# A change to a kernel

A Trainium2 kernel in raw Bass. Each change is traced through the code before it is run; then its result is given, and at the end why.

## The inputs

From the reference program:

~~~python
D_MODEL = 1024
BATCH = 1
SEQ = 512
DEPTH = 2
DEC_BATCH = 8
DEC_SEQ = 4
PAST_LEN = 4096
PAGE_SIZE = 128
HEAD_DIM = 64
N_HEADS = D_MODEL // HEAD_DIM
N_KV_HEADS_A = 4
WINDOW_A = 128
DILATED_GROUPS = ((128, 1), (512, 4), (2048, 16))
N_GROUPS_B = len(DILATED_GROUPS)
BLOCK = 128
NUM_BUCKETS = 32
MAX_DISTANCE = 2048
D_FF = ((8 * D_MODEL // 3 + 127) // 128) * 128
ALPHA = (2 * DEPTH) ** 0.25
BETA = (8 * DEPTH) ** -0.25
LN_EPS = 1e-5
NEG_INF = -1e30
N_LAYERS_A = (DEPTH + 1) // 2
N_LAYERS_B = DEPTH // 2
QKV_A = (N_HEADS + 2 * N_KV_HEADS_A) * HEAD_DIM
QKV_B = N_GROUPS_B * 3 * N_HEADS * HEAD_DIM
SCALE = HEAD_DIM ** -0.5
kernel_name = "hybrid_swa_sink_dilated_macaron_deepnorm_step"
_drawn_inputs = setup_inputs
def setup_inputs(seed: int = 0) -> dict:
    key = jax.random.key(seed)
    ks = jax.random.split(key, 20)
    f32 = jnp.float32
    nrm = lambda k, shape, scale: jax.random.normal(k, shape, f32) * scale
    lb_a = min(WINDOW_A, PAST_LEN)
    lb_b = [min(w, PAST_LEN) for (w, _) in DILATED_GROUPS]
    return {
        "x_prompt": nrm(ks[0], (BATCH, SEQ, D_MODEL), 1.0),
        "x_sample": nrm(ks[1], (DEC_BATCH, DEC_SEQ, D_MODEL), 1.0),
        "cache_a_kv": nrm(ks[2], (N_LAYERS_A, DEC_BATCH, lb_a, 2, N_KV_HEADS_A, HEAD_DIM), 1.0),
        "cache_b1_kv": nrm(ks[3], (N_LAYERS_B, DEC_BATCH, lb_b[0], 2, N_HEADS, HEAD_DIM), 1.0),
        "cache_b2_kv": nrm(ks[4], (N_LAYERS_B, DEC_BATCH, lb_b[1], 2, N_HEADS, HEAD_DIM), 1.0),
        "cache_b3_kv": nrm(ks[5], (N_LAYERS_B, DEC_BATCH, lb_b[2], 2, N_HEADS, HEAD_DIM), 1.0),
        "rel_bias_table": nrm(ks[6], (NUM_BUCKETS, N_HEADS), 0.3),
        "ln_gain": 1.0 + nrm(ks[7], (DEPTH, 3, D_MODEL), 0.02),
        "ln_bias": nrm(ks[8], (DEPTH, 3, D_MODEL), 0.02),
        "ffn_w_gate": nrm(ks[9], (DEPTH, 2, D_MODEL, D_FF), D_MODEL ** -0.5),
        "ffn_w_up": nrm(ks[10], (DEPTH, 2, D_MODEL, D_FF), D_MODEL ** -0.5),
        "ffn_w_down": nrm(ks[11], (DEPTH, 2, D_FF, D_MODEL), BETA * D_FF ** -0.5),
        "attn_a_w_qkv": nrm(ks[12], (N_LAYERS_A, D_MODEL, QKV_A), D_MODEL ** -0.5),
        "attn_a_w_o": nrm(ks[13], (N_LAYERS_A, N_HEADS * HEAD_DIM, D_MODEL), BETA * (N_HEADS * HEAD_DIM) ** -0.5),
        "attn_a_sinks": nrm(ks[14], (N_LAYERS_A, N_HEADS), 0.5),
        "attn_b_w_qkv": nrm(ks[15], (N_LAYERS_B, D_MODEL, QKV_B), D_MODEL ** -0.5),
        "attn_b_w_o": nrm(ks[16], (N_LAYERS_B, N_HEADS * HEAD_DIM, D_MODEL), BETA * (N_HEADS * HEAD_DIM) ** -0.5),
    }
def setup_inputs(seed=0):
    import zlib
    import numpy as np
    out = dict(_drawn_inputs(seed))
    spreads = {}
    factors = {'rel_bias_table': 2.83, 'attn_a_sinks': 8.0}
    for name, (base, spread) in spreads.items():
        noise = np.random.default_rng([zlib.crc32(name.encode()), seed]).standard_normal(out[name].shape)
        drawn = base * np.exp(spread * noise) if base else spread * noise
        out[name] = __import__('jax').numpy.asarray(drawn.astype(out[name].dtype))
    for name, factor in factors.items():
        out[name] = (out[name] * factor).astype(out[name].dtype)
    return out
~~~

## The kernel

This version passes the check below. Parts that the changes do not touch are left out, as marked.

~~~python
from contextlib import ExitStack
import numpy as np
import concourse.bass as bass
from concourse import mybir
F32 = mybir.dt.float32
F32R = mybir.dt.float32r
ALU = mybir.AluOpType
ACT = mybir.ActivationFunctionType
AX_X = mybir.AxisListType.X
P = 128
D_MODEL = 1024
KC = D_MODEL // P
SEQ = 512
NS = 8
DEC = 4
SAMPLE = NS * DEC
TOK = SEQ + SAMPLE
HALF = TOK // 2
# ... lines 19 to 22 left out
HEADS = 16
HD = 64
# ... lines 25 to 30 left out
BLK = 128
NBLK = SEQ // BLK
DILATION = (1, 4, 16)
NUM_BUCKETS = 32
MAX_DISTANCE = 2048
QKV_A = (HEADS + 2 * KV_A) * HD
RAW = 4
KV_SLOTS = 12
KEY_BANKS = 4
LINE_X, LINE_Y = 384, 256
LINES = LINE_X + 2 * LINE_Y
# ... lines 42 to 83 left out
def build(nc, t, o):
    oh_lines, oh_dec = t["c_lines"], t["c_dec"]
    ND = oh_dec.shape[1]
    N0 = BLK + DEC - 1
    with ExitStack() as ctx:
        def sem(name):
            return ctx.enter_context(nc.semaphore(name))
# ... lines 91 to 100 left out
        xh = sb("xh", [P, KC, TOK], F32R)
        xl = sb("xl", [P, KC, TOK], F32R)
# ... lines 103 to 105 left out
        ident = sb("ident", [P, P])
# ... lines 107 to 122 left out
        with ExitStack() as s:
            xin = sb("xin", [P, NBLK, D_MODEL], F32, s)
            xsin = sb("xsin", [SAMPLE, D_MODEL], F32, s)
            tab = sb("tab", [NUM_BUCKETS + 1, HEADS], F32, s)
            oh1 = sb("oh1", [NUM_BUCKETS + 1, LINES], F32, s)
            oh2 = sb("oh2", [NUM_BUCKETS + 1, ND], F32, s)
            lin1 = sb("lin1", [HEADS, LINES], F32, s)
            lin2 = sb("lin2", [HEADS, ND], F32, s)
# ... lines 131 to 152 left out
        with ExitStack() as outer:
            new_a = {"q": sb("dqTa", [P, 1, KC, SAMPLE], F32, outer), "k": sb("dkNa", [P, 1, KV_A // 2, SAMPLE], F32, outer)}
            kv_a = [sb(f"dkva{i}", [P, KV_A * HD], F32, outer) for i in range(KV_SLOTS)]
            with ExitStack() as s:
                RA = attn_first(s, "a", HEADS)
# ... lines 158 to 168 left out
        with ExitStack() as outer:
            new_b = {"q": sb("dqTb", [P, 3, KC, SAMPLE], F32, outer), "k": sb("dkNb", [P, 3, KC, SAMPLE], F32, outer)}
            with ExitStack() as s:
                RB = attn_first(s, "b", PAIRS)
                for m in ("q", "k"):
                    RB[m] = [sb(f"{m}b{i}", [P, 4, SEQ], F32, s) for i in range(2)]
                RB["v"] = [sb(f"vb{i}", [P, NBLK, SEQ], F32, s) for i in range(2)]
                RB["st"] = [sb(f"stb{i}", [P, TOK], F32, s) for i in range(3)]
                RB["o"] = [sb(f"ob{i}", [P, NBLK, SEQ], F32, s) for i in range(2)]
                RB["md"] = [sb(f"mdb{i}", [P, NBLK, 2, PAIRS], F32, s) for i in range(2)]
                RB["mo"] = [sb(f"mob{i}", [P, NBLK, 2, PAIRS], F32, s) for i in range(2)]
                RB["t"] = [sb(f"tb{i}", [P, NBLK, PAIRS], F32, s) for i in range(5)]
                RB["at"] = sb("at", [P, 4, SEQ], F32, s)
            with ExitStack() as s:
                DB = decode_regime(s, "b", 3, HEADS, None)
        RA["new"], RB["new"] = new_a, new_b
        bank = [ctx.enter_context(nc.psum_tensor(f"bank{i}", [P, 512], F32)) for i in range(8)]
        raw_in = [sem(f"raw_in{i}") for i in range(RAW)]
        wh_rdy, wl_rdy = sem("wh_rdy"), sem("wl_rdy")
        mm_done = sem("mm_done")
        acc_free = [sem(f"acc_free{i}") for i in range(2)]
        hh_rdy, hl_rdy = sem("hh_rdy"), sem("hl_rdy")
        z_add = [sem(f"z_add{i}") for i in range(2)]
        half_done, ln_root = sem("half_done"), sem("ln_root")
        c_mm, c_rdy, z_sh, z0_rdy = (sem(n) for n in ("c_mm", "c_rdy", "z_sh", "z0_rdy"))
        sq_rdy, st_read, s_add, q_add = sem("sq_rdy"), sem("st_read"), sem("s_add"), sem("q_add")
# ... lines 195 to 202 stand in the diff
        kt_out = [sem(f"kt_out{i}") for i in range(2)]
        ss_out = [sem(f"ss_out{i}") for i in range(2)]
        v_out = sem("v_out")
        sc_done, sm_done, nm_done, ex_done, pt_done, ptc_done, pv_done, oev_done = (
            sem(n) for n in ("sc_done", "sm_done", "nm_done", "ex_done", "pt_done", "ptc_done", "pv_done", "oev_done"))
        bias_ld, md_out, md_in, cmb_v, cmb_a, cmb_r, ow_rdy, sink_rdy = (
            sem(n) for n in ("bias_ld", "md_out", "md_in", "cmb_v", "cmb_a", "cmb_r", "ow_rdy", "sink_rdy"))
        ot_done, ot_a, ot_v, sp_h, sp_l = (sem(n) for n in ("ot_done", "ot_a", "ot_v", "sp_h", "sp_l"))
        d_kv = [sem(f"d_kv{i}") for i in range(KV_SLOTS)]
        d_kc = [sem("d_kc_act"), sem("d_kc_dve")]
        d_half, d_nk = sem("d_half"), sem("d_nk")
        (d_cz, d_cst, d_zero, d_prep, d_vn, d_qd, d_kt, d_sc, d_sv, d_sx, d_nm, d_ex, d_rc, d_pt, d_ptc, d_pv, d_msk, d_oc, d_dup,
         d_fin, d_ta, d_tv) = (
            sem("d_" + n) for n in ("cz", "cst", "zero", "prep", "vn", "qd", "kt", "sc", "sv", "sx", "nm", "ex", "rc", "pt", "ptc",
                                    "pv", "msk", "oc", "dup", "fin", "ta", "tv"))
        out_t, out_ca, out_cv, out_done, new_done = (sem(n) for n in ("out_t", "out_ca", "out_cv", "out_done", "new_done"))
        copy_done = [sem(f"copy_done{i}") for i in range(5)]
        class Phase:
            def __init__(self, kind, units, chunks, dmas=1, l=None, f=None, ffn=None):
                self.kind, self.units, self.chunks, self.dmas = kind, units, chunks, dmas
                self.l, self.f, self.ffn = l, f, ffn
        phases = []
# ... lines 225 to 238 left out
        up, down, qkv, wo = {}, {}, {}, {}
# ... lines 240 to 253 left out
        halves = [slice(0, HALF), slice(HALF, TOK)]
# ... lines 255 to 384 left out
        LINE_ITS = UP_ITS
        LINE_ROWS = P // LINE_ITS
# ... lines 387 to 393 left out
        for ph in phases:
# ... lines 395 to 398 left out
                st0.append(st0[-1] + 1 + len(TAIL[ph.kind]))
                add0.append(add0[-1] + first - 1)
        def sq_count(n, m, h=None):
            ev = sq_events[n]
            return sq0[n] + (ev.index((m, None)) if (m, None) in ev else ev.index((m, h))) + 1
        def st_count(n, m, h):
# ... lines 405 to 410 stand in the diff
            return x[:, FC - KC:FC, 0:P]
        block = ctx.enter_context(nc.Block())
        @block.sync
        def _(sp):
            sp.dma_start(ident[:], t["c_ident"]).then_inc(cst_ld, 16)
# ... lines 416 to 423 stand in the diff
                sp.dma_start(dst, src).then_inc(copy_done[f], 16)
            def keep_window(ffn, r0, rows):
                n = slice(2 * ffn, 2 * ffn + 2)
                for layer in range(2):
                    src = caches[layer, 0][0, n].rearrange("n r w h d -> n r (w h d)")[:, bass.ds(r0 + DEC, rows), :]
                    dst = states_s[layer, 0][0, n].rearrange("n r w h d -> n r (w h d)")[:, bass.ds(r0, rows), :]
                    sp.dma_start(dst, src).then_inc(copy_done[2 * DEPTH], 16)
            def load_unit(ph, it, j):
                sp.wait_ge(wl_rdy, it * RAW + (ph.u0 + j + 1))
                if ph.kind == "up":
                    w = t["ffn_w_gate" if j % 2 == 0 else "ffn_w_up"][ph.l, ph.f]
                    src = w.rearrange("(c p) (f n) -> p c f n", p=P, n=P)[:, :, bass.ds(it * 2 + j // 2, 1), :]
                    sp.dma_start(raw[j][:, 0:KC, :], src.rearrange("p c f n -> p c (f n)")).then_inc(raw_in[j], 16)
                elif ph.kind == "down":
                    w = t["ffn_w_down"][ph.l, ph.f].rearrange("(u c p) (m n) -> p u c m n", p=P, n=P, u=2)
                    src = w[:, j % 2, :, bass.ds(it * 2 + j // 2, 1), :]
                    sp.dma_start(raw[j][:], src.rearrange("p c m n -> p c (m n)")).then_inc(raw_in[j], 16)
                elif ph.kind == "qkv":
                    r = ph.run
                    w = t["attn_b_w_qkv"][0].rearrange("(c p) (k r j n) -> p c k r j n", p=P, r=2, j=4, n=P)
                    src = w[:, :, bass.ds(it + 3 * r.items[0][1], 1), r.rnd, j, :]
                    sp.dma_start(raw[j][:, 0:KC, :], src.rearrange("p c k n -> p c (k n)")).then_inc(raw_in[j], 16)
                elif ph.dmas == 1:
                    w = t["attn_b_w_o"][0].rearrange("(c p) (m n) -> p c m n", p=P, n=P)
                    src = w[:, :, bass.ds(it * RAW + j, 1), :]
                    sp.dma_start(raw[j][:, 0:KC, :], src.rearrange("p c m n -> p c (m n)")).then_inc(raw_in[j], 16)
                else:
                    w = t["attn_a_w_o"][0].rearrange("(g h r d) (m n) -> g h d r m n", g=2, h=2, d=HD, n=P)
                    for g in range(2):
                        for h in range(2):
                            src = w[g, h][:, :, bass.ds(it * RAW + j, 1), :].rearrange("d r m n -> d r (m n)")
                            sp.dma_start(raw[j][h * HD:(h + 1) * HD, 4 * g:4 * g + 4, :], src).then_inc(raw_in[j], 16)
            def keep(ph, it, j):
                if ph.kind == "up":
                    keep_rows(2, 2 * ph.ffn + j % 2, it * (2 * UP_ROWS) + (j // 2) * UP_ROWS, UP_ROWS, ph.ffn)
                elif ph.kind == "down" and j < 2:
                    keep_rows(1, 2 * ph.ffn + j % 2, it * B2_ROWS, B2_ROWS, ph.ffn)
                elif ph.kind == "down":
                    keep_rows(2, 2 * ph.ffn + j % 2, it * DOWN_ROWS + UP_ITS * 2 * UP_ROWS, DOWN_ROWS, ph.ffn)
            def load_units(ph, first, end=None):
                with sp.Fori(first, end or ph.units // RAW) as it:
                    for j in range(RAW):
                        load_unit(ph, it, j)
                        keep(ph, it, j)
                    if ph.kind == "up":
                        keep_window(ph.ffn, it * LINE_ROWS, LINE_ROWS)
                    if ph is up[0, 0]:
                        sp.wait_ge(line_o, 32)
                        repeat_lines(it * LINE_ROWS, LINE_ROWS)
            def load_first(ph):
                for j in range(RAW):
                    load_unit(ph, 0, j)
# ... lines 476 to 486 left out
            def load_bias(ps):
                R = ps.R
# ... lines 489 to 495 left out
                if ps is pass_a:
                    sp.wait_ge(line_x, 48 * (LINE_ITS + 1))
                    for g in range(2):
                        for h in range(2):
                            dst = R["bias"][:].rearrange("p (g r h) k -> p g h r k", g=2, h=2)[:, g, h]
                            sp.dma_start(dst, toeplitz(0, g * 8 + h * 4, 4, 2 * BLK)).then_inc(bias_ld, 16)
                            with nc.allow_non_contiguous_dma(reason="4 sinks"):
                                dst = R["sink"][:].rearrange("p (g r h) -> p g h r", g=2, h=2)[:, g, h]
                                src = t["attn_a_sinks"][0:1, g * 8 + h * 4:g * 8 + h * 4 + 4]
# ... lines 505 to 522 left out
            def repeat_lines(r0, rows):
                for l, c0 in enumerate((0, LINE_X, LINE_X + LINE_Y)):
                    W = lines_d[l].shape[2]
                    dst = lines_d[l][:, bass.ds(r0, rows), :]
                    sp.dma_start(dst, once_d[:, None, c0:c0 + W].to_broadcast([HEADS, rows, W])).then_inc(line_x, 16)
            def load_decode_constants(layer):
                D = LAYER[layer]["D"]
# ... lines 530 to 532 left out
                with nc.allow_non_contiguous_dma(reason="one value per partition"):
                    for tau in range(DEC):
# ... lines 535 to 539 left out
                        if layer:
                            src = dec_lines_d[:, N0:N0 + 2 * BLK].rearrange("h (g r) -> h g r", g=2)
                            sp.dma_start(D["bc"][rows, 1:3, :], src).then_inc(d_cst, 16)
# ... lines 543 to 554 left out
            def load_decode(layer):
                D, G = LAYER[layer]["D"], LAYER[layer]["G"]
# ... lines 557 to 560 left out
                for g in range(G):
                    sp.dma_start(D["vn"][g * SAMPLE:(g + 1) * SAMPLE, :], kv_d[layer][:, g, 1, :]).then_inc(d_vn, 16)
                load_ring(layer, KV_SLOTS, None)
            peeled = 0
            for ph in phases:
                if ph is qkv[0]:
                    load_qkv_a(ph, range(2 * RAW))
                    load_bias(pass_a)
                    load_ring(0, 0, KV_SLOTS)
                    load_qkv_a(ph, range(2 * RAW, ph.units))
                elif ph.kind == "qkv":
                    if not peeled:
                        load_first(ph)
                    last = ph.units // RAW - 1
                    load_units(ph, 1, last)
                    load_bias(pass_b[2 * ph.run.rnd + (ph.run.items[0][1] > 0)])
                    load_units(ph, last, last + 1)
                elif ph.kind == "down":
                    load_first(ph)
                    if ph.l == 0 and ph.f == 0:
                        load_norms()
                        repeat_lines(LINE_ITS * LINE_ROWS, P - LINE_ITS * LINE_ROWS)
                    if ph.l == 0:
                        load_decode_constants(ph.f)
# ... lines 585 to 590 stand in the diff
                peeled = int(ph.kind == "qkv")
                if peeled:
                    load_first(ph.next)
                if ph is qkv[0]:
                    load_decode(0)
                if ph is qkv[1, 1, 1]:
                    load_decode(1)
            for b in range(NBLK + 1):
                sp.wait_ge(out_ca, b + 1)
                sp.wait_ge(out_cv, b + 1)
                if b < NBLK:
                    sp.dma_start(o["y_prompt"][0, b * P:(b + 1) * P, :], yout[:, b, :]).then_inc(out_done, 16)
                else:
                    sp.dma_start(o["y_sample"].rearrange("n t d -> (n t) d"), yout[0:SAMPLE, NBLK, :]).then_inc(out_done, 16)
            for f in range(2 * DEPTH):
                sp.wait_ge(copy_done[f], 16 * RAW * (UP_ITS + DOWN_ITS))
# ... lines 607 to 612 left out
            sp.wait_ge(out_done, 16 * (NBLK + 1))
        @block.tensor
        def _(pe):
            def gemm(slot, ks, hi, lo, s, hs, start, stop):
                for k in ks:
# ... lines 618 to 622 left out
                    for h in hs:
                        last = pe.matmul(acc(s, h), third(hh, k) if slot == 2 else wh[slot][:, k, :], hi(k)[:, halves[h]], start=False, stop=end)
                return last
            def x_hi_(k):
                return xh[:, k, :]
            def x_lo_(k):
                return xl[:, k, :]
            def unit(ph, it, j, slot=None):
                pe.wait_ge(wl_rdy, it * RAW + (ph.u0 + j + 5))
                pe.wait_ge(acc_free[j % 2], it * 2 + (ph.t0 // 2 + j // 2 + 2))
                gemm(j % 2 if slot is None else slot, range(KC), x_hi_, x_lo_, j % 2, (0, 1), True, True).then_inc(mm_done, 1)
            def first_unit(ph, n, ks):
# ... lines 635 to 637 left out
                for k in ks:
                    pe.wait_ge(x_lo[0], KC * n + k + 1)
                    gemm(0, [k], x_hi_, x_lo_, 0, (0,), True, k == KC - 1)
            def first_units(ph, n):
                first_unit(ph, n, range(FIRST_KS, KC))
                pe.wait_ge(wl_rdy, ph.u0 + 6)
                pe.wait_ge(acc_free[1], ph.t0 // 2 + 2)
                for k in range(KC):
                    gemm(1, [k], x_hi_, x_lo_, 1, (0,), True, k == KC - 1)
                for k in range(KC):
                    pe.wait_ge(x_lo[1], KC * n + k + 1)
                    for j in range(2):
                        mm = gemm(j, [k], x_hi_, x_lo_, j, (1,), True, k == KC - 1)
                        if k == KC - 1:
                            mm.then_inc(mm_done, 1)
            def all_read(ph):
                for s in range(2):
                    pe.wait_ge(acc_free[s], (ph.t0 + ph.tiles) // 2 + 2)
            def centre(n):
                for h in range(2):
                    pe.wait_ge(z_add[h], KC * n + 1)
                    mm = pe.matmul(bank[4 + h][:, 0:HALF], ones_c[:], z[:, 0, halves[h]], start=True, stop=True)
                mm.then_inc(c_mm, 1)
            def sums(n):
                pe.wait_ge(s_add, add0[n + 1])
                for h in range(2):
                    pe.matmul(bank[4 + h][:, 0:HALF], ones[:], sil[0][:, halves[h]], start=True, stop=False)
                pe.wait_ge(q_add, add0[n + 1])
                for h in range(2):
                    mm = pe.matmul(bank[6 + h][:, 0:HALF], ones[:], sil[1][:, halves[h]], start=True, stop=False)
                mm.then_inc(st_read, 1)
            def stats(n, m, h):
# ... lines 670 to 672 left out
                pe.matmul(bank[6 + h][:, 0:HALF], ones[:], sqb[m % 2][:, halves[h]], start=False, stop=m == KC - 1).then_inc(st_read, 1)
# ... lines 674 to 678 left out
            def project_down(ph, n):
# ... lines 680 to 682 left out
                def weights_ready(i):
                    pe.wait_ge(wl_rdy, ph.u0 + i + 5)
                    pe.wait_ge(hl_rdy, FC * ph.ffn + (FC if i % 2 else FU) + 2)
# ... lines 686 to 705 left out
            def project_wo(ph, n):
# ... lines 707 to 717 left out
                for i in (6, 7):
                    pe.wait_ge(wl_rdy, ph.u0 + i + 5)
                    acc_ready(ph, n, i)
                    mm = part(i, (0,))
# ... lines 722 to 751 left out
            def attention(ps, run):
                R = ps.R
# ... lines 754 to 757 left out
                def scores(k, i, blk):
                    pe.wait_ge(sm_done, ps.u0 + k + 1)
                    for hd in range(2):
                        rows = slice(hd * HD, (hd + 1) * HD)
                        if ps.dilated:
                            cols = [(g, g * P, slice(blk * P, (blk + 1) * P), i) for g in range(2)]
                        else:
                            c0 = first_col(ps, blk)
                            cols = [(0, c0, slice((blk - 1) * P + c0, (blk + 1) * P), i // 4 if ps is pass_a else i)]
                        for g, c, keys, kt_ in cols:
                            n = keys.stop - keys.start
                            mm = pe.matmul(bank[6 * hd + k % 2][:, c:c + n], R["q"][g][rows, i, blk * P:(blk + 1) * P],
                                           R["k"][g][rows, kt_, keys], start=True, stop=True, tile_position=(hd * HD, 0))
                    mm.then_inc(sc_done, 1)
                def turn(k, i, blk):
                    pe.wait_ge(ex_done, ps.u0 + k + 1)
                    pe.wait_ge(ptc_done, ps.u0 + k + 1)
                    for hd in range(2):
                        for kb in range(first_col(ps, blk) // P, 2):
                            c = hd * 256 + kb * P
                            mm = pe.transpose(bank[4 + k % 2][:, c:c + P], R["st"][k % 3][:, c:c + P], ident[:])
                    mm.then_inc(pt_done, 1)
                def values(k, i, blk):
# ... lines 781 to 783 left out
                    for hd in range(2):
                        kbs = range(first_col(ps, blk) // P, 2)
                        for kb in kbs:
# ... lines 787 to 789 left out
                            mm = pe.matmul(bank[2 + k % 2][:, hd * P:(hd + 1) * P], R["kt"][k % 2][:, c:c + P], src,
# ... lines 791 to 797 left out
            def outputs_a():
                for b in range(NBLK):
                    pe.wait_ge(ow_rdy, b + 1)
                for p_ in range(PAIRS):
                    if p_ >= 2:
                        pe.wait_ge(ot_v, p_ - 1)
                    for b in range(NBLK):
                        mm = pe.transpose(bank[6 + p_ % 2][:, b * P:(b + 1) * P], RA["o"][0][:, b, p_ * P:(p_ + 1) * P], ident[:])
                    mm.then_inc(ot_done, 1)
            def outputs_b(r):
                pe.wait_ge(ow_rdy, NBLK + 8 * (r + 1))
                for p_ in range(4):
                    if p_ >= 2:
                        pe.wait_ge(ot_v, PAIRS + 4 * r + p_ - 1)
                    for y in range(2):
                        for b in range(NBLK):
                            mm = pe.transpose(bank[6 - 2 * (p_ % 2) + y][:, b * P:(b + 1) * P], RB["o"][y][:, b, p_ * P:(p_ + 1) * P], ident[:])
                    mm.then_inc(ot_done, 1)
            def decode(layer):
# ... lines 817 to 824 left out
                def keys_major(n, g):
                    for h in L["halves"][n, g]:
# ... lines 827 to 831 left out
                        for c in range(h.chunks):
                            src = D["kv"][x.slot][:, (h.first + c) * P:(h.first + c + 1) * P]
                            mm = pe.transpose(bank[h.bank][:, c * P:(c + 1) * P], src, ident[:])
                        mm.then_inc(d_kt, 1)
                def scores_(n, g):
# ... lines 837 to 848 left out
                    for c in range(C):
                        for tau in range(DEC):
                            kT = L["halves"][n, g][(tau if g else 0) * (C // 4 or 1)].kT
                            mm = pe.matmul(bank[4][32 * tau:32 * tau + 32, g * (P + SAMPLE):(g + 1) * (P + SAMPLE)],
# ... lines 853 to 875 left out
                def cached_values(n, g):
# ... lines 877 to 879 left out
                    for c in range(kv * HD // w):
                        for tau in range(DEC):
                            x = tiles[tau if g else 0]
                            mm = pe.matmul(bank[6 + c][32 * tau:32 * tau + 32, 0:w], D["pT"][n % 2][:, g, 32 * tau:32 * tau + 32],
                                           D["kv"][x.slot][:, c * w:(c + 1) * w], start=False, stop=g == G - 1,
                                           tile_position=(0, 32 * tau), skip_group_check=True)
                    mm.then_inc(d_pv, 1)
# ... lines 887 to 912 left out
                        if n < NS:
                            scores_(n, 2)
                pe.wait_ge(d_dup, layer + 1)
                for n in range(NS):
                    mm = pe.transpose(bank[n // 4][:, (n % 4) * P:(n % 4 + 1) * P], D["ot"][:, n * P:(n + 1) * P], ident[:])
                mm.then_inc(d_fin, 1)
# ... lines 919 to 935 stand in the diff
                if ph.kind == "up":
                    first_units(ph, n_norm)
                    for j in range(2, RAW):
                        unit(ph, 0, j, 2 if j == 2 and ph is not phases[0] else None)
                    with pe.Fori(1, ph.units // RAW) as it:
                        for j in range(RAW):
                            unit(ph, it, j)
                elif ph.kind == "down":
                    project_down(ph, n_norm)
                    n_norm += 1
                elif ph.kind == "qkv":
                    qkv_run(ph, n_norm)
                    if ph is qkv[0]:
# ... lines 949 to 967 left out
            for b in range(NBLK + 1):
# ... lines 969 to 973 left out
                for c in range(KC):
                    mm = pe.transpose(bank[2 * (b % 2) + c // 4][0:w, (c % 4) * P:(c % 4 + 1) * P], z[:, c, b * P:b * P + w], ident[:])
                mm.then_inc(out_t, 1)
# ... lines 977 to 1035 left out
        def _(act):
# ... lines 1037 to 1071 left out
            def affine(n, h, q, last):
                for c in (2 * q, 2 * q + 1):
                    act.wait_ge(ln_nrm, 16 * n + 8 * h + c + 1)
                    v = z[:, c, halves[h]]
                    act.activation(v if last else xh[:, c, halves[h]], v, ACT.Identity, bias=shift[:, n, c:c + 1]).then_inc(ln_xh, 1)
            def project(ph, n):
                down, nxt = ph.kind == "down", ph.next
                if n == 0:
                    act.wait_ge(norm_ld, 16 * 6 * DEPTH)
# ... lines 1081 to 1108 left out
                if nxt:
                    split(nxt, 1, 1, 0)
                mean_square(n, 1)
                affine(n, 0, 3, not nxt)
                root(n, 1)
                if nxt and nxt.kind == "up":
# ... lines 1115 to 1123 stand in the diff
                    if i == 0 and ph.paired:
                        pass
                    elif i + 1 < r.n:
                        split(ph, i + 1, (i + 1) % RAW, (i + 1) // RAW)
                    else:
                        split(ph.next, 0, 0, 0)
                    if i % 2 == 0:
                        stage_tile(act, act.copy, r, i)
                    if i >= 1 and (i - 1) % 2 == 1:
                        keep_tokens(act, act.copy, r, i - 1)
                    if ph is qkv[1, 1, 0] and i in (3, 6):
                        weights(i // 3)
                keep_tokens(act, act.copy, r, r.n - 1)
            def attention(ps, rn):
                R = ps.R
# ... lines 1139 to 1148 left out
                def copy(k, i, blk):
                    c0 = first_col(ps, blk)
                    act.wait_ge(pt_done, ps.u0 + k + 3)
                    act.wait_ge(pv_done, ps.u0 + k + 1)
                    v = R["kt"][k % 2][:].rearrange("p (h k) -> p h k", h=2)[:, :, c0:256]
                    act.copy(v, bank[4 + k % 2][:].rearrange("p (h k) -> p h k", h=2)[:, :, c0:256]).then_inc(ptc_done, 1)
# ... lines 1155 to 1160 left out
            def outputs_a():
                for p_ in range(PAIRS):
                    act.wait_ge(ot_done, p_ + 1)
                    act.copy(xh[:, p_, 0:SEQ], bank[6 + p_ % 2][:]).then_inc(ot_a, 1)
# ... lines 1165 to 1178 left out
            def decode(layer):
                L = LAYER[layer]
                D, G = L["D"], L["G"]
                W = G * (P + SAMPLE) + (1 if layer == 0 else 0)
                def keep_keys(n, g):
                    for h in L["halves"][n, g]:
                        if h.by == 0:
# ... lines 1186 to 1189 left out
                            act.copy(D["kT"][h.kT][:, h.first:h.first + h.chunks, 0:P], v).then_inc(d_kc[0], 1)
# ... lines 1191 to 1194 left out
                def keep_probs(n):
# ... lines 1196 to 1199 left out
                    act.copy(D["pT"][n % 2][0:G * SAMPLE, G, :], bank[5][0:G * SAMPLE, G * P:(G + 1) * P]).then_inc(d_ptc, 1)
# ... lines 1201 to 1218 left out
                for i in range(2):
                    for h in range(2):
                        dst, src = own_columns(layer, xh, i, h)
                        last = act.copy(dst, src)
                last.then_inc(d_ta, 1)
            act.wait_ge(cst_ld, 16 * 4)
# ... lines 1225 to 1236 stand in the diff
            for ph in phases:
                if ph.kind == "qkv":
                    run(ph)
                    if ph is qkv[0]:
                        attention(pass_a, ph.run)
                        weights(0)
# ... lines 1243 to 1254 left out
                elif ph.kind == "up":
# ... lines 1256 to 1259 left out
            for b in range(NBLK + 1):
                w = P if b < NBLK else SAMPLE
                act.wait_ge(out_t, b + 1)
                act.copy(yout[0:w, b, 0:512], bank[2 * (b % 2)][0:w, :]).then_inc(out_ca, 1)
        @block.vector
        def _(dve):
            steps = {"cmb": 0}
            def split(ph, i, j, it):
                dve.wait_ge(wh_rdy, i + (ph.u0 + 1))
                v = wh[j % 2][:, 0:ph.chunks, :]
                dve.tensor_tensor(wl[j % 2][:, 0:ph.chunks, :], raw[j][:, 0:ph.chunks, :], v.bitcast(F32), ALU.subtract).then_inc(wl_rdy, 1)
            def split_third(ph):
                dve.wait_ge(wh_rdy, ph.u0 + 2 + 1)
                dve.tensor_tensor(third_all(hl), raw[2][:, 0:KC, :], third_all(hh).bitcast(F32), ALU.subtract).then_inc(wl_rdy, 1)
            def read(ph, it, j):
                if ph.kind == "up" and j % 2 == 1:
                    b = j // 2
                    dve.wait_ge(mm_done, it * RAW + (ph.u0 + j + 3))
# ... lines 1278 to 1313 left out
            def low(n, h, q):
                for c in (2 * q, 2 * q + 1):
                    dve.wait_ge(ln_xh, 16 * n + 8 * h + c + 1)
                    dve.scalar_tensor_tensor(xl[:, c, halves[h]], z[:, c, halves[h]], shift[:, n, c:c + 1],
                                             xh[:, c, halves[h]].bitcast(F32), ALU.add, ALU.subtract).then_inc(x_lo[h], 1)
            def project(ph, n):
# ... lines 1320 to 1349 left out
                    low(n, 0, 3)
                for q in range(4):
                    deviate(n, 1, q)
                    scale(n, 1, q)
                    if nxt and q:
                        low(n, 1, q - 1)
                if nxt:
# ... lines 1357 to 1366 stand in the diff
                    if i == 0 and ph.paired:
                        pass
                    elif i + 1 < r.n:
                        split(ph, i + 1, (i + 1) % RAW, (i + 1) // RAW)
                    else:
                        split(ph.next, 0, 0, 0)
# ... lines 1373 to 1376 left out
                    if ph is qkv[1, 1, 0] and i in (3, 6):
                        group_weights(0, i // 3 - 1)
            def attention(ps, rn):
                R = ps.R
                dve.wait_ge(bias_ld, BIAS_LD[ps.n])
                def add_bias(k, i, blk):
# ... lines 1383 to 1385 left out
                    x = R["st"][k % 3][:, 0:SEQ].rearrange("p (h k) -> p h k", h=2)[:, :, c0:256]
# ... lines 1387 to 1397 left out
            def step(ins):
                steps["cmb"] += 1
                ins.then_inc(cmb_v, 1)
# ... lines 1401 to 1444 left out
            def decode(layer):
# ... lines 1446 to 1474 left out
                def own_heads(n):
# ... lines 1476 to 1483 left out
                    for c in range(kv * HD // w):
                        m = D["mask"][:, c * q:(c + 1) * q, None].to_broadcast([P, q, HD])
                        src = bank[6 + c][:, 0:w].rearrange("p (h d) -> p h d", d=HD)
# ... lines 1487 to 1494 left out
                for n in range(NS + 2):
# ... lines 1496 to 1507 left out
                    elif n >= 2:
# ... lines 1509 to 1515 left out
                for i in range(2):
                    for h in range(2):
                        dst, src = own_columns(layer, xl, i, h)
                        hi, _ = own_columns(layer, xh, i, h)
                        last = dve.tensor_tensor(dst, src, hi.bitcast(F32), ALU.subtract)
                last.then_inc(d_tv, 1)
            dve.memset(tab[NUM_BUCKETS:NUM_BUCKETS + 1, :], 1.0).then_inc(setup, 1)
# ... lines 1523 to 1534 stand in the diff
            for ph in phases:
                if ph.kind == "qkv":
                    run(ph)
                    if ph is qkv[0]:
                        attention(pass_a, ph.run)
                        mo = RA["mo"][0]
                        for b in range(NBLK):
# ... lines 1542 to 1559 left out
                elif ph.kind == "up":
# ... lines 1561 to 1564 left out
                    n_norm += 1
            for b in range(NBLK + 1):
                w = P if b < NBLK else SAMPLE
                dve.wait_ge(out_t, b + 1)
                dve.tensor_copy(yout[0:w, b, 512:1024], bank[2 * (b % 2) + 1][0:w, :]).then_inc(out_cv, 1)
        @block.gpsimd
        def _(pool):
# ... lines 1572 to 1577 stand in the diff
                    else:
                        pool.tensor_scalar(z[:, c, :], z[:, c, :], ALPHA, None, ALU.mult).then_inc(ln_ax, 1)
            def centre(n):
                pool.wait_ge(ln_ax, KC * (n + 1))
                pool.wait_ge(c_rdy, n + 1)
                for m in (1, 2, 0, 3, 4, 5, 6, 7):
                    ins = pool.tensor_tensor(z[:, m, :], z[:, m, :], rstd[:], ALU.subtract)
                    if m:
                        ins.then_inc(z_sh, 1)
                    else:
                        ins.then_inc(z0_rdy, 1)
# ... lines 1589 to 1600 left out
            def hidden(ph):
                with pool.Fori(0, FC // 2) as it:
                    for b in range(2):
                        pool.wait_ge(acc_free[1], it * 2 + (ph.t0 // 2 + b + 3))
                        hi = hh[:, bass.ds(it * 2 + b, 1), :].rearrange("p o n -> p (o n)")
                        lo = hl[:, bass.ds(it * 2 + b, 1), :].rearrange("p o n -> p (o n)")
                        pool.tensor_copy(hi, h32[b][:]).then_inc(hh_rdy, 1)
                        pool.wait_ge(hh_rdy, it * 2 + (FC * ph.ffn + b + 1))
                        pool.tensor_tensor(lo, h32[b][:], hi.bitcast(F32), ALU.subtract).then_inc(hl_rdy, 1)
            def store_out(r, i):
# ... lines 1611 to 1620 left out
                if kind == "k":
                    src, s_ = r.R["kt"][b][:].rearrange("p (c n) -> p c n", c=NBLK), kt_out[b]
                else:
                    src, s_ = r.R["v"][gi][:, :, p_ * P:(p_ + 1) * P], v_out
# ... lines 1625 to 1773 left out
~~~

## The check

Each version is built for the chip and then run in the instruction-level simulator with its race detector on. The run must end, and the outputs must be finite and agree with the reference within bounds. A version can fail by a data race, a semaphore race, a deadlock, NaN or inf, wrong values, a read of memory that it has not written, or a refusal by the build. The simulator fills memory that was never written with NaN and refuses most reads of bytes that still belong to an earlier tile. The race detector takes semaphore waits and drains, with what follows from them, as order. Queue order serves between TensorE's matmuls and transposes, except in the row-tile case below; on another engine it does not order a compute instruction's write after an earlier compute instruction's read, whatever the distance. It also counts as data races, when nothing orders them, two engines on one PSUM bank and 32-partition quadrant, reads included; two matmuls from different row tiles of one tiling mode into one bank and quadrant; and two Pool instructions in which different Q7 cores both read or both write the same 16 partitions, the cores being counted from each operand's start partition. A wait on an engine's compute instruction covers its earlier compute instructions. Most reads of SBUF or PSUM bytes last written under another tensor's name are refused, padding included.

## Change 1, to the kernel above

~~~diff
--- before.py
+++ after.py
@@ -195,8 +195,10 @@
         ln_msq, ln_dev, ln_rs, ln_nrm, ln_xh = (sem("ln_" + n) for n in ("msq", "dev", "rs", "nrm", "xh"))
         x_lo = [sem(f"x_lo{i}") for i in range(2)]
         ln_aff, x_hi, ln_ax = (sem(n) for n in ("ln_aff", "x_hi", "ln_ax"))
-        in_ld, cst_ld, norm_ld, setup, init_t, line_t, line_c, line_o, line_x = (
-            sem(n) for n in ("in_ld", "cst_ld", "norm_ld", "setup", "init_t", "line_t", "line_c", "line_o", "line_x"))
+        in_ld = [sem(f"in_ld{b}") for b in range(NBLK + 1)]
+        x_cp = sem("x_cp")
+        cst_ld, norm_ld, setup, init_t, line_t, line_c, line_o, line_x = (
+            sem(n) for n in ("cst_ld", "norm_ld", "setup", "init_t", "line_t", "line_c", "line_o", "line_x"))
         tr_done = sem("tr_done")
         tr_free = [sem(f"tr_free{i}") for i in range(2)]
         qk_cp = sem("qk_cp")
@@ -405,6 +407,7 @@
             ev = sq_events[n]
             return st0[n] + 2 + ev[add0[n + 1] - add0[n] + 1:].index((m, h))
         FIRST_KS = 3
+        X_BANKS = ((0, 1), (2, 3), (6, 7), (4, 5))
         def third(x, k):
             return x[:, FC - KC + k, 0:P]
         def third_all(x):
@@ -416,8 +419,9 @@
             sp.dma_start(tab[0:NUM_BUCKETS, :], t["rel_bias_table"]).then_inc(cst_ld, 16)
             sp.dma_start(oh1[:], oh_lines).then_inc(cst_ld, 16)
             sp.dma_start(oh2[:], oh_dec).then_inc(cst_ld, 16)
-            sp.dma_start(xin[:], t["x_prompt"][0].rearrange("(b p) d -> p b d", p=P)).then_inc(in_ld, 16)
-            sp.dma_start(xsin[:], t["x_sample"].rearrange("n t d -> (n t) d")).then_inc(in_ld, 16)
+            for b in range(NBLK):
+                sp.dma_start(xin[:, b, :], t["x_prompt"][0, b * P:(b + 1) * P, :]).then_inc(in_ld[b], 16)
+            sp.dma_start(xsin[:], t["x_sample"].rearrange("n t d -> (n t) d")).then_inc(in_ld[NBLK], 16)
             def keep_rows(g, n, r0, rows, f):
                 src = caches[1, g][0, n].rearrange("r w h d -> r (w h d)")[bass.ds(r0 + DEC, rows), :]
                 dst = states_s[1, g][0, n].rearrange("r w h d -> r (w h d)")[bass.ds(r0, rows), :]
@@ -585,6 +589,14 @@
                     keep_window(ph.ffn, UP_ITS * LINE_ROWS, BLK - DEC - UP_ITS * LINE_ROWS)
                     for j in range(RAW):
                         keep(ph, 0, j)
+                    load_units(ph, 1)
+                elif ph is up[0, 0]:
+                    load_first(ph)
+                    for j in range(RAW):
+                        keep(ph, 0, j)
+                    keep_window(ph.ffn, 0, LINE_ROWS)
+                    sp.wait_ge(line_o, 32)
+                    repeat_lines(0, LINE_ROWS)
                     load_units(ph, 1)
                 else:
                     load_units(ph, peeled)
@@ -919,17 +931,22 @@
                 pe.wait_ge(d_tv, layer + 1)
             pe.wait_ge(cst_ld, 16 * 4)
             pe.wait_ge(setup, 2)
-            pe.matmul(bank[0][0:HEADS, :], tab[:], oh1[:, 0:512], start=True, stop=True)
-            pe.matmul(bank[1][0:HEADS, 0:LINES - 512], tab[:], oh1[:, 512:LINES], start=True, stop=True)
-            pe.matmul(bank[2][0:HEADS, 0:ND], tab[:], oh2[:], start=True, stop=True).then_inc(line_t, 1)
-            pe.wait_ge(in_ld, 32)
-            pe.wait_ge(line_c, 1)
+            pe.matmul(bank[4][0:HEADS, :], tab[:], oh1[:, 0:512], start=True, stop=True)
+            pe.matmul(bank[5][0:HEADS, 0:LINES - 512], tab[:], oh1[:, 512:LINES], start=True, stop=True)
+            pe.matmul(bank[6][0:HEADS, 0:ND], tab[:], oh2[:], start=True, stop=True).then_inc(line_t, 1)
+            for b in range(NBLK):
+                pe.wait_ge(in_ld[b], 16)
+                if b == 2:
+                    pe.wait_ge(line_c, 1)
+                for c in range(KC):
+                    mm = pe.transpose(bank[X_BANKS[b][c // 4]][:, (c % 4) * P:(c % 4 + 1) * P], xin[:, b, c * P:(c + 1) * P], ident[:])
+                    if c % 4 == 3:
+                        mm.then_inc(init_t, 1)
+            pe.wait_ge(in_ld[NBLK], 16)
+            pe.wait_ge(x_cp, 2)
             for c in range(KC):
-                if c >= 4:
-                    pe.wait_ge(ln_aff, c - 3)
-                for b in range(NBLK):
-                    pe.transpose(bank[c % 4][:, b * P:(b + 1) * P], xin[:, b, c * P:(c + 1) * P], ident[:])
-                pe.transpose(bank[4 + c % 4][:, 0:SAMPLE], xsin[:, c * P:(c + 1) * P], ident[0:SAMPLE, 0:SAMPLE]).then_inc(init_t, 1)
+                mm = pe.transpose(bank[3][:, c * SAMPLE:(c + 1) * SAMPLE], xsin[:, c * P:(c + 1) * P], ident[0:SAMPLE, 0:SAMPLE])
+            mm.then_inc(init_t, 1)
             first_unit(phases[0], 0, range(FIRST_KS))
             n_norm = 0
             for ph in phases:
@@ -1115,9 +1132,18 @@
                     split_third(nxt)
                 for q in range(4):
                     affine(n, 1, q, not nxt)
-            def high(k, c):
-                act.wait_ge(ln_aff, KC * k + c + 1)
-                act.copy(xh[:, c, :], z[:, c, :]).then_inc(x_hi, 1)
+            def first_x(b):
+                cols, src = slice(b * P, (b + 1) * P), bank[X_BANKS[b][0]][:].rearrange("p (c n) -> p c n", n=P)
+                act.wait_ge(init_t, 2 * b + 1)
+                act.copy(z[:, 0:4, cols], src).then_inc(ln_aff, 1)
+                act.copy(xh[:, 0:4, cols], src).then_inc(x_hi, 1)
+                act.wait_ge(x_cp, b + 1)
+                act.copy(xh[:, 4:8, cols], z[:, 4:8, cols]).then_inc(x_hi, 1)
+            def first_samples():
+                act.wait_ge(init_t, 2 * NBLK + 1)
+                src = bank[3][:, 0:KC * SAMPLE].rearrange("p (c n) -> p c n", n=SAMPLE)
+                act.copy(z[:, :, SEQ:TOK], src).then_inc(ln_aff, 1)
+                act.copy(xh[:, :, SEQ:TOK], src).then_inc(x_hi, 1)
             def run(ph):
                 r = ph.run
                 for i in range(r.n):
@@ -1225,12 +1251,12 @@
             act.wait_ge(line_c, 2)
             act.dma_start(once_d, lin1[:]).then_inc(line_o, 16)
             act.dma_start(dec_lines_d, lin2[:]).then_inc(line_o, 16)
-            for c in range(KC):
-                act.wait_ge(init_t, c + 1)
-                act.copy(z[:, c, 0:SEQ], bank[c % 4][:])
-                act.copy(z[:, c, SEQ:TOK], bank[4 + c % 4][:, 0:SAMPLE]).then_inc(ln_aff, 1)
-                high(0, c)
+            first_x(0)
+            first_x(1)
             split(phases[0], 0, 0, 0)
+            first_x(2)
+            first_x(3)
+            first_samples()
             split(phases[0], 1, 1, 0)
             act.wait_ge(line_o, 32)
             n_norm = 0
@@ -1357,10 +1383,20 @@
                     low(n, 1, 3)
                 if nxt and nxt.kind == "up":
                     split_third(nxt)
-            def low_first(c):
-                dve.wait_ge(x_hi, c + 1)
-                for h in range(2):
-                    dve.tensor_tensor(xl[:, c, halves[h]], z[:, c, halves[h]], xh[:, c, halves[h]].bitcast(F32), ALU.subtract).then_inc(x_lo[h], 1)
+            def first_x(b):
+                cols = slice(b * P, (b + 1) * P)
+                dve.wait_ge(init_t, 2 * b + 2)
+                dve.tensor_copy(z[:, 4:8, cols], bank[X_BANKS[b][1]][:].rearrange("p (c n) -> p c n", n=P)).then_inc(x_cp, 1)
+                dve.wait_ge(ln_aff, b + 1)
+                for q in range(2):
+                    dve.wait_ge(x_hi, 2 * b + q + 1)
+                    v = slice(4 * q, 4 * q + 4)
+                    ins = dve.tensor_tensor(xl[:, v, cols], z[:, v, cols], xh[:, v, cols].bitcast(F32), ALU.subtract)
+                    if b == 2:
+                        ins.then_inc(x_lo[0], 4)
+            def first_samples():
+                dve.wait_ge(x_hi, 2 * NBLK + 1)
+                dve.tensor_tensor(xl[:, :, SEQ:TOK], z[:, :, SEQ:TOK], xh[:, :, SEQ:TOK].bitcast(F32), ALU.subtract).then_inc(x_lo[1], KC)
             def run(ph):
                 r = ph.run
                 for i in range(r.n):
@@ -1523,12 +1559,15 @@
             dve.wait_ge(cst_ld, 16 * 4)
             dve.tensor_reduce(half_rows[:], ident[:].rearrange("p (h x) -> p h x", h=2), AX_X, ALU.add).then_inc(d_half, 1)
             dve.wait_ge(line_t, 1)
-            dve.tensor_copy(lin1[:, 0:512], bank[0][0:HEADS, :])
-            dve.tensor_copy(lin1[:, 512:LINES], bank[1][0:HEADS, 0:LINES - 512])
-            dve.tensor_copy(lin2[:], bank[2][0:HEADS, 0:ND]).then_inc(line_c, 2)
-            for c in range(KC):
-                low_first(c)
+            dve.tensor_copy(lin1[:, 0:512], bank[4][0:HEADS, :])
+            dve.tensor_copy(lin1[:, 512:LINES], bank[5][0:HEADS, 0:LINES - 512])
+            dve.tensor_copy(lin2[:], bank[6][0:HEADS, 0:ND]).then_inc(line_c, 2)
+            first_x(0)
+            first_x(1)
             split(phases[0], 0, 0, 0)
+            first_x(2)
+            first_x(3)
+            first_samples()
             split(phases[0], 1, 1, 0)
             dve.wait_ge(line_o, 32)
             n_norm = 0
@@ -1572,6 +1611,8 @@
             def scale_x(k):
                 for h in range(2):
                     pool.wait_ge(x_lo[h], KC * (k + 1))
+                if k == 0:
+                    pool.wait_ge(ln_aff, NBLK + 1)
                 for c in range(KC):
                     if k:
                         pool.tensor_scalar(z[:, c, :], z[:, c, :], shift[:, k - 1, c:c + 1], ALPHA, ALU.add, ALU.mult).then_inc(ln_ax, 1)
~~~

### Trace

1. The hunks in order:
- Semaphores: `in_ld` becomes five semaphores, and `x_cp` is new.
- `X_BANKS` = (0,1), (2,3), (6,7), (4,5).
- SP: `xin` is loaded as four block DMAs, one semaphore each, and `xsin` on `in_ld[4]`.
- SP: `up[0, 0]` gets a branch that unrolls trip 0, then `load_units(ph, 1)`.
- PE: line matmuls move from banks 0–2 to 4–6. x transposes go block by block; samples go to bank 3.
- ACT: `high` gives way to `first_x` and `first_samples`, and split 0 sits between blocks 1 and 2.
- DVE: `low_first` gives way to `first_x` and `first_samples`; line copies read banks 4–6.
- Pool: `scale_x` gains `ln_aff >= NBLK + 1` at k = 0.

2. Semaphores and loads. Five more are created. The printed declarations come to about 120, against the 256 on the core, of which some are reserved, so space is likely no concern. Each `xin[:, b, :]` is [128, 1024], as is `x_prompt[0, b*P:(b+1)*P, :]`. The PE waits `in_ld[b] >= 16` before block b and `in_ld[NBLK]` before the samples. One DMA per semaphore means 16 is that DMA's full count.

3. SP branch. Old trip 0 of `load_units(ph, 0)` ran load_unit and keep for j = 0..3, then `keep_window(ffn, 0, LINE_ROWS)`, the `line_o` wait and `repeat_lines(0, LINE_ROWS)`. The new code does these same calls with it = 0, all four loads first. `load_units(ph, 1)` runs the remaining trips, so `copy_done` and `line_x` totals are unchanged. Does the `line_o` wait starve ACT's splits? No: the raw loads are issued before it, and ACT issues the two `line_o` DMAs before `first_x(0)`, needing only `line_c` 2.

4. PE banks, first trips. Line matmuls write banks 4, 5, 6, and DVE reads them, the third copy giving `line_c` +2. Blocks 0 and 1 write banks 0–3, which nothing printed has used before. Block 2 writes 6 and 7 after `if b == 2: pe.wait_ge(line_c, 1)`, which covers DVE's reads of 4, 5 and 6, the earlier copies included. Block 3 writes 4 and 5 behind the same wait. Sample transposes write bank 3, last read by DVE in `first_x(1)`, which raises `x_cp` to 2; `pe.wait_ge(x_cp, 2)` closes that reuse.

5. `init_t` counts. Each block adds 1 at c = 3 and 1 at c = 7: 1, 2, then 3, 4, up to 7, 8; samples make 9. ACT waits 2b+1 (1, 3, 5, 7), reading X_BANKS[b][0] after its four transposes. DVE waits 2b+2, reading X_BANKS[b][1]. While ACT reads bank 0 the PE writes bank 1, so there is no shared bank. ACT reads 0, 2, 6, 4, 3; DVE reads 1, 3, 7, 5. Bank 3 is the only one both read, and step 4 separates them.

6. Same-engine read after write on DVE. `first_x` writes z[:, 4:8, cols], then subtracts from it at q = 1. Does anything but queue order stand between? DVE's copy raises `x_cp`; ACT waits `x_cp >= b + 1`, copies into xh, and raises `x_hi` to 2b+2; DVE waits `x_hi >= 2*b + q + 1` = 2b+2. The chain passes through ACT, so the VectorE read-after-write warning in the Trainium skill is met by a semaphore. For q = 0, ACT wrote z and xh, and `x_hi >= 2b+1` covers both.

7. ACT/DVE/PE cycles. ACT `first_x(0)` needs init_t 1, then x_cp 1, which DVE gives after init_t 2 alone. DVE then needs `ln_aff` 1 and `x_hi` 1, given before ACT's x_cp wait. Block 1 is alike. Both then run split 0: ACT needs raw[0], DVE needs `wh_rdy`. Meanwhile the PE needs only `line_c`, the input loads and `x_cp` 2, reached before the splits. The body of ACT's split is left out; its first use of wh[0] was already ahead of any PE work.

8. Early split as a memory question. Split 0 now writes wh[0] and wl[0] while the PE may still read `xin` blocks 2 and 3. Could they share bytes? Their declarations are left out. They serve every phase beside the "a" and "b" scopes, so they cannot live inside the closed xin scope, though the overlap cannot be excluded from printed lines. `raw` is DMA-filled without an xin wait, as before. For other later tenants, such as hidden's hh writes, `acc_free[1]` follows PE products, which follow the transposes.

9. `x_lo` counts and half boundaries. HALF = 272. Half 0 needs blocks 0, 1 and columns 256–271 of block 2. At b = 2, q = 0 gives +4 and q = 1 gives +4: total 8 = KC. PE at k = 0 waits 1, satisfied at 4: chunks 0–3 of blocks 0–2 are finished. k = 4 waits 5, satisfied only at 8. Half 1 (272–543) needs blocks 2, 3 and samples; the sample subtract gives +8 last. Each total is KC, so `KC * n + k + 1` for n = 1 keeps its base. xh is covered too, since DVE waited on `x_hi` first.

10. First GEMM banks. The body of `acc` is left out; centring and statistics use 4–7, so accumulators appear to be 0–3. `first_unit` writes acc(0,0) after `x_lo[0] >= 1`, by which time blocks 0 and 1 are evacuated. Might acc(1,0) be bank 3, still holding samples? It waits `wl_rdy` u0+6, and split 1 follows `first_samples` on DVE, which waited `x_hi >= 9`, after ACT's reads of bank 3. Half 1 waits `x_lo[1]`. Either layout within 0–3 closes.

11. Pool. `scale_x(0)` overwrites z. Readers are ACT's xh copies and DVE's subtracts; `x_lo[1] >= 8` follows all subtracts, the last after `x_hi` 9, covering ACT. ACT's z writes are also covered by `ln_aff >= 5`: four blocks plus samples give exactly 5, so it does not hang.

12. Removed names and legality. `high` and `low_first` lose their printed callers. The old `ln_aff` total was 8 and is now 5; `x_hi` goes from 8 to 9; the printed waits all fit. Unseen users of these are not guessed at. The new PSUM views are [P, 4, 128] within one 2 KiB bank and [P, 8, 32]; ACT and DVE may read them, and writes go to SBUF. Sample transposes take [32, 128] with a 32×32 identity into [128, 32], all in one row tile. Columns written run 0–255 and the read is 0:256. z and xl columns 0–543 are all written before use.

13. Weighing. No ordering gap or count mismatch appears in printed lines. The riskiest new access is the sample transposes into bank 3 after DVE's read, closed by `pe.wait_ge(x_cp, 2)`; next is DVE's read of its own z, closed through `x_hi`. What remains is the unseen placement of wh and wl and any unseen use of the altered semaphores. The forecast is a pass.

Verdict before the run: it passes the check (chance of passing: 88 in 100).

### Result

The version passed the check. It also gave the right result on a Trainium2 chip.

## Why change 1 passed

A near version failed with a data race:

~~~text
PsumBankConflict: PSUM bank conflict (core 0): DVE READ(bank0) and the earlier Activation READ(bank0) both use PSUM bank 0, partitions 0-31, and nothing orders them: the earlier instruction is Activation instruction #5 and engine DVE is only synchronized with Activation instructions through #3.
Prior Instruction I-17398 : ACT TensorCopy out=[dt.float32@sb_z_set:[[4352, 128], [544, 4], [1, 128]]] in=[dt.float32@bank0_set:[[512, 128], [1, 512]]]  update:S[ln_aff]++1
[cut]
~~~

From that version to this one (the hunks that bear on the fault; 2 others are left out):

~~~diff
--- before.py
+++ after.py
@@ -1137,14 +1134,15 @@
                     affine(n, 1, q, not nxt)
             def first_x(b):
-                cols = slice(b * P, (b + 1) * P)
-                for q in range(2):
-                    act.wait_ge(init_t, 2 * b + q + 1)
-                    act.copy(xh[:, 4 * q:4 * q + 4, cols], bank[X_BANKS[b][q]][:].rearrange("p (c n) -> p c n", n=P)).then_inc(x_hi, 1)
-                act.copy(z[:, 0:4, cols], bank[X_BANKS[b][0]][:].rearrange("p (c n) -> p c n", n=P)).then_inc(ln_aff, 1)
+                cols, src = slice(b * P, (b + 1) * P), bank[X_BANKS[b][0]][:].rearrange("p (c n) -> p c n", n=P)
+                act.wait_ge(init_t, 2 * b + 1)
+                act.copy(z[:, 0:4, cols], src).then_inc(ln_aff, 1)
+                act.copy(xh[:, 0:4, cols], src).then_inc(x_hi, 1)
+                act.wait_ge(x_cp, b + 1)
+                act.copy(xh[:, 4:8, cols], z[:, 4:8, cols]).then_inc(x_hi, 1)
             def first_samples():
                 act.wait_ge(init_t, 2 * NBLK + 1)
                 src = bank[3][:, 0:KC * SAMPLE].rearrange("p (c n) -> p c n", n=SAMPLE)
+                act.copy(z[:, :, SEQ:TOK], src).then_inc(ln_aff, 1)
                 act.copy(xh[:, :, SEQ:TOK], src).then_inc(x_hi, 1)
-                act.copy(z[:, :, SEQ:TOK], src).then_inc(ln_aff, 1)
             def run(ph):
                 r = ph.run
@@ -1388,16 +1386,16 @@
             def first_x(b):
                 cols = slice(b * P, (b + 1) * P)
+                dve.wait_ge(init_t, 2 * b + 2)
+                dve.tensor_copy(z[:, 4:8, cols], bank[X_BANKS[b][1]][:].rearrange("p (c n) -> p c n", n=P)).then_inc(x_cp, 1)
+                dve.wait_ge(ln_aff, b + 1)
                 for q in range(2):
                     dve.wait_ge(x_hi, 2 * b + q + 1)
-                    hi = xh[:, 4 * q:4 * q + 4, cols]
-                    ins = dve.tensor_tensor(xl[:, 4 * q:4 * q + 4, cols], bank[X_BANKS[b][q]][:].rearrange("p (c n) -> p c n", n=P),
-                                            hi.bitcast(F32), ALU.subtract)
+                    v = slice(4 * q, 4 * q + 4)
+                    ins = dve.tensor_tensor(xl[:, v, cols], z[:, v, cols], xh[:, v, cols].bitcast(F32), ALU.subtract)
                     if b == 2:
                         ins.then_inc(x_lo[0], 4)
-                dve.tensor_copy(z[:, 4:8, cols], bank[X_BANKS[b][1]][:].rearrange("p (c n) -> p c n", n=P)).then_inc(x_cp, 1)
             def first_samples():
                 dve.wait_ge(x_hi, 2 * NBLK + 1)
-                src = bank[3][:, 0:KC * SAMPLE].rearrange("p (c n) -> p c n", n=SAMPLE)
-                dve.tensor_tensor(xl[:, :, SEQ:TOK], src, xh[:, :, SEQ:TOK].bitcast(F32), ALU.subtract).then_inc(x_lo[1], KC)
+                dve.tensor_tensor(xl[:, :, SEQ:TOK], z[:, :, SEQ:TOK], xh[:, :, SEQ:TOK].bitcast(F32), ALU.subtract).then_inc(x_lo[1], KC)
             def run(ph):
                 r = ph.run
~~~

The likeliest break is two engines reading one PSUM bank while x is unpacked. DVE needs each element after ACT has rounded it into `xh`, so a second read of the bank is tempting.

The near version did that. ACT raised `x_hi` on its `xh` copies and then read `X_BANKS[b][0]` again for `z`. DVE waited only on `x_hi` and subtracted straight from the bank. The message names ACT's `z` copy from bank0 as the earlier instruction, #5, with DVE synchronized only through #3. DVE's side is likely the q = 0 subtract.

Here each bank of a block has one reader. ACT reads `X_BANKS[b][0]` for both `z` and `xh`. DVE reads `X_BANKS[b][1]` once, into `z[:, 4:8, cols]`. The subtract takes `z[:, v, cols]` from SBUF, after `dve.wait_ge(ln_aff, b + 1)` and the `x_hi` wait. ACT's `xh[:, 4:8, cols]` comes from `z`, after `act.wait_ge(x_cp, b + 1)`. The samples in bank 3 are read by ACT alone, and the PE writes them there after `x_cp` 2, which follows DVE's read of block 1 from that bank.

The deciding rule, from the check and the PSUM skill page: two engines on one bank and quadrant collide when nothing orders them, reads included. The version passed in the simulator and, separately, gave the right result on a chip.

The trace in hindsight. The forecast was right. Step 5 decided it, by giving ACT and DVE different banks of each block; step 6 closed DVE's use of its own `z` through `x_cp` and `x_hi`.

Step 5, "Bank 3 is the only one both read", is false: DVE's line copies read 4, 5 and 6, and ACT later reads 6 and 4, so both read 3, 4 and 6. `line_c` before block 2, then `init_t`, orders 4 and 6; `x_cp` 2, then `init_t`, orders 3.

Step 7, "already ahead of any PE work", is false: the old split 0 followed `act.wait_ge(init_t, c + 1)` up to 8, after those transposes.

Step 8 left the placement of `wh` and `wl` open, and step 10 guessed `acc`'s banks. The pass settles that neither fails here.

To carry over. When PSUM evacuation is split between ScalarE and VectorE, list every reader of each bank and check that a semaphore follows the other engine's last read, not just its first; otherwise give each bank one reader and pass the value on through SBUF.
